# A change to a kernel

A Trainium2 kernel in raw Bass. Each change is traced through the code before it is run; then its result is given, and at the end why.

## The inputs

From the reference program:

~~~python
D_MODEL = 1024
BATCH = 1
SEQ = 256
DEPTH = 2
N_EVEN = (DEPTH + 1) // 2
N_ODD = DEPTH // 2
MIX_WIDTH = D_MODEL
HEAD_DIM = 64
GMLP_GROUPS = 4
GMLP_CHUNK = 128
GMLP_DIM = MIX_WIDTH // 2 // GMLP_GROUPS
GMLP_WIDTH = GMLP_GROUPS * GMLP_DIM
MOBA_HEADS = (MIX_WIDTH // 2) // HEAD_DIM
MOBA_WIDTH = MOBA_HEADS * HEAD_DIM
MOBA_BLOCK = 256
MOBA_TOPK = 3
MOBA_Q_BLOCK = 64
ROPE_THETA = 500000.0
ROPE_DIM = HEAD_DIM // 4
SB_HEADS = MIX_WIDTH // HEAD_DIM
SB_Q_BLOCK = 128
PEER_HEADS = 8
PEER_NKEYS = 128
PEER_NEXPERTS = PEER_NKEYS * PEER_NKEYS
PEER_DKEY = 256
PEER_TOPK = 16
PEER_TOKEN_CHUNK = 128
EVEN_IN = 2 * GMLP_WIDTH + 3 * MOBA_WIDTH
ODD_IN = 3 * SB_HEADS * HEAD_DIM
EPS = 1e-6
kernel_name = "hybrid_gmlp_moba_stickbreak_peer"
_drawn_inputs = setup_inputs
def setup_inputs(seed: int = 0) -> dict:
    key = jax.random.key(seed)
    ks = jax.random.split(key, 20)
    nrm = jax.random.normal
    f32 = jnp.float32
    D = D_MODEL
    return {
        "x": nrm(ks[0], (BATCH, SEQ, D), f32),
        "c": nrm(ks[1], (BATCH, D), f32),
        "w_mod": nrm(ks[2], (DEPTH, D, 6 * D), f32) * (0.5 * D ** -0.5),
        "b_mod": nrm(ks[3], (DEPTH, 6 * D), f32) * 0.02,
        "norm_mix": 1.0 + 0.02 * nrm(ks[4], (DEPTH, D), f32),
        "norm_ffn": 1.0 + 0.02 * nrm(ks[5], (DEPTH, D), f32),
        "even_w_in": nrm(ks[6], (N_EVEN, D, EVEN_IN), f32) * D ** -0.5,
        "gmlp_v_gain": 1.0 + 0.02 * nrm(ks[7], (N_EVEN, GMLP_GROUPS, GMLP_DIM), f32),
        "gmlp_w_s": nrm(ks[8], (N_EVEN, GMLP_GROUPS, GMLP_CHUNK, GMLP_CHUNK), f32) * GMLP_CHUNK ** -0.5,
        "gmlp_b_s": 1.0 + 0.02 * nrm(ks[9], (N_EVEN, GMLP_GROUPS, GMLP_CHUNK), f32),
        "moba_q_gain": 1.0 + 0.02 * nrm(ks[10], (N_EVEN, HEAD_DIM), f32),
        "moba_k_gain": 1.0 + 0.02 * nrm(ks[11], (N_EVEN, HEAD_DIM), f32),
        "even_w_out": nrm(ks[12], (N_EVEN, MIX_WIDTH, D), f32) * MIX_WIDTH ** -0.5,
        "odd_w_in": nrm(ks[13], (N_ODD, D, ODD_IN), f32) * D ** -0.5,
        "odd_w_out": nrm(ks[14], (N_ODD, MIX_WIDTH, D), f32) * MIX_WIDTH ** -0.5,
        "peer_w_q": nrm(ks[15], (DEPTH, D, PEER_HEADS * PEER_DKEY), f32) * D ** -0.5,
        "peer_subkeys": nrm(ks[16], (DEPTH, PEER_HEADS, 2, PEER_NKEYS, PEER_DKEY // 2), f32) * (PEER_DKEY // 2) ** -0.5,
        "peer_u": nrm(ks[17], (DEPTH, PEER_NEXPERTS, D), f32) * D ** -0.5,
        "peer_v": nrm(ks[18], (DEPTH, PEER_NEXPERTS, D), f32),
    }
def setup_inputs(seed=0):
    import zlib
    import numpy as np
    out = dict(_drawn_inputs(seed))
    spreads = {}
    factors = {'gmlp_v_gain': 4.157, 'gmlp_b_s': 3.329, 'moba_q_gain': 5.358, 'moba_k_gain': 5.675}
    for name, (base, spread) in spreads.items():
        noise = np.random.default_rng([zlib.crc32(name.encode()), seed]).standard_normal(out[name].shape)
        drawn = base * np.exp(spread * noise) if base else spread * noise
        out[name] = __import__('jax').numpy.asarray(drawn.astype(out[name].dtype))
    for name, factor in factors.items():
        out[name] = (out[name] * factor).astype(out[name].dtype)
    return out
~~~

## The kernel

This version passes the check below. Parts that the changes do not touch are left out, as marked.

~~~python
from contextlib import ExitStack
import numpy as np
import concourse.bass as bass
from concourse import mybir
D, T, P = 1024, 256, 128
C = D // P
TT = T // P
HEADS, TOPK, NKEYS = 8, 16, 128
SLOTS = HEADS * TOPK
MODC = 6 * C
HALF = NKEYS // 2
GROUP, STEP = 4, 8
STEPS = T // STEP
EVEN_T, ODD_T, OUT_T, WQ_T = 20, 24, 8, 16
GM = 4
LAYERS = 2
ROPE_HALF, HEAD = 8, 64
EPS = 1e-6
NEG = -1e30
RAW = 4
MOD_FIRST, MOD_MIX, MOD_WQ, MOD_ALL = C, 20, 4, LAYERS * MODC // 2
BEFORE_D = MOD_FIRST + MOD_MIX + MOD_WQ
class Count:
    def __init__(self):
        self.n = 0
    def add(self, k=1):
        self.n += k
        return self.n
class Body:
    def __init__(self, eng, sem):
        self.eng, self.sem, self.n = eng, sem, 0
    def seq(self, ins):
        self.n += 1
        ins.then_inc(self.sem, 1)
        self.wait()
    def go(self, ins):
        self.n += 1
        ins.then_inc(self.sem, 1)
    def wait(self, back=0):
        self.eng.wait_ge(self.sem, self.n - back)
    def end(self):
        self.eng.sem_clear(self.sem)
        self.n = 0
class Tile:
    def __init__(self, first, dyn=0):
        self.st, self.dyn = first, dyn
        self.slot, self.pair = first % RAW, first % 2
    def count(self, k=0):
        return self.st + k + self.dyn
    def loaded(self):
        return 16 * (self.st // RAW + 1) + (16 // RAW) * self.dyn
    def has(self, k):
        return self.st >= k or not isinstance(self.dyn, int)
def program(nc, A, O):
    f32, f32r, u32, bf16 = mybir.dt.float32, mybir.dt.float32r, mybir.dt.uint32, mybir.dt.bfloat16
    ALU, ACT, AX = mybir.AluOpType, mybir.ActivationFunctionType, mybir.AxisListType
    ctx = ExitStack()
    with ctx:
        def sb(name, shape, dt=f32):
            return ctx.enter_context(nc.sbuf_tensor(name, shape, dt))
        def sem(name):
            return ctx.enter_context(nc.semaphore(name))
        arena = sb("arena", [P, NKEYS * T])
# ... lines 64 to 73 left out
        iota8 = sb("iota8", [P, NKEYS, STEP], bf16)
        ident, ones, iota = sb("ident", [P, P]), sb("ones", [P, P]), sb("iota", [P, P])
        kept_c = nc.dram_tensor("kept_c", (1, D), f32, kind="Internal").ap()
        modv = sb("modv", [P, LAYERS, MODC])
# ... lines 78 to 82 left out
        gainA = sb("gainA", [P, C])
        small = sb("small", [P, 64])
        def carve(at):
            place = [at]
# ... lines 87 to 117 left out
        assert at_high[0] <= 30720
        subk = carve(30720)[0](2 * HEADS, P)
        AFTER_NORM = NKEYS * T // 2 + 2 * C * T + 2 * T
        scores = carve(AFTER_NORM)[0](HEADS, TT, 2, P)
        qT = carve(AFTER_NORM + 4096)[0](2 * HEADS, T)
        high, at_high = carve(AFTER_NORM + 4096)
        cur, cur2 = high(TT, 2, P), high(TT, 2, P)
        v16, i16 = high(TT, 2, TOPK), high(TT, 2, TOPK, dt=u32)
        cand, cand2 = high(TT, TOPK, TOPK), high(TT, TOPK, TOPK)
        best, pos = high(TT, TOPK), high(TT, TOPK, dt=u32)
        posA, posB = high(TT, TOPK, dt=u32), high(TT, TOPK, dt=u32)
        keys, places = high(TT, 2, TOPK), high(TT, 2, TOPK)
        eq, picked = high(TT, TOPK, TOPK), high(TT, TOPK)
        bestS, keyI, keyJ = high(TT, HEADS, TOPK), high(TT, HEADS, TOPK), high(TT, HEADS, TOPK)
        ssum = high(TT, HEADS)
        rest = high(T)
        assert at_high[0] <= 30720
        ysb = carve(NKEYS * T // 2)[0](TT, D)
        bank = [ctx.enter_context(nc.psum_tensor(f"bank{b}", [P, 512], f32)) for b in range(8)]
        def stream_bank(t):
            return bank[4 + t.slot][:, 0:T]
        def norm_bank(k):
            return bank[0 if k == 2 else 2]
        const_in, mix_in, subk_in = sem("const_in"), sem("mix_in"), sem("subk_in")
# ... lines 142 to 151 left out
        exp_c, c_ready, c_kept, c_back = sem("exp_c"), sem("c_ready"), sem("c_kept"), sem("c_back")
# ... lines 153 to 159 left out
        z_ln, sp_ready, cum_ready = sem("z_ln"), sem("sp_ready"), sem("cum_ready")
        cur_ready, cur_used, picks_ready, keys_done = (sem(n) for n in (
            "cur_ready", "cur_used", "picks_ready", "keys_done"))
        sc_ready, sc_used, best_ready, bexp, gates_ready, routeT = (sem(n) for n in (
            "sc_ready", "sc_used", "best_ready", "bexp", "gates_ready", "routeT"))
# ... lines 165 to 172 left out
                n += tiles
                a += tiles if by == "a" else 0
            base.append(b)
            acts.append(ae)
        SRC = [{"proj": A["even_in"], "out": A["even_out"]}, {"proj": A["odd_in"], "out": A["odd_out"]}]
        MHI = 2 * C + 1
        block = ctx.enter_context(nc.Block())
        @block.sync
        def _(sp):
            def load(t, src):
                if t.has(RAW):
                    sp.wait_ge(lo_done, t.count(1 - RAW))
                sp.dma_start(raw[:, t.slot, :], src).then_inc(raw_in[t.slot], 16)
            def load_all(src, first, count, body=RAW):
                with sp.Fori(0, count // body) as i:
                    for s in range(body):
                        load(Tile(first + s, i * body), src[i * body + s])
            sp.dma_start(cact, A["c"].broadcast_to([P, D])).then_inc(c_in, 16)
            def load_mod(q):
                if q >= 4:
                    sp.wait_ge(mod_used, 2 * (q - 3))
                sp.dma_start(modw[:, q % 4, :, :], A["w_mod"][q]).then_inc(mod_first_in[q % 4], 16)
            for q in range(4):
                load_mod(q)
            for dst, name in ((xT[:, :, :], "xT"), (norms[:, :, :, :], "norms"), (bmod[:, :, :], "bmod"),
                              (ident[:, :], "ident"), (ones[:, :], "ones"), (iota[:, :], "iota")):
                sp.dma_start(dst, A[name]).then_inc(const_in, 16)
            for l in range(LAYERS):
                b = base[l]
                proj, out = SRC[l]["proj"], SRC[l]["out"]
                if l == 0:
                    for q in range(4, MOD_FIRST):
                        load_mod(q)
                for s in range(RAW):
                    load(Tile(b["proj"] + s), proj[s])
                if l:
                    sp.wait_ge(x_ready, 16)
                mix = [(maskKQ, "maskKQ"), (negU, "negU"), (negones, "negones")] if l else [
                    (vg.rearrange("p a b -> p (a b)"), "v_gain"), (bs.rearrange("p a b -> p (a b)"), "b_s"),
                    (wsT, "wsT"), (gmask, "gmask"), (blk64, "blk64"), (rotM, "rotM"), (ropeC, "ropeC"),
                    (ropeS, "ropeS"), (maskQK, "maskQK"), (small[:, 0:2], "qk_gain")]
                for dst, name in mix:
                    src = A[name].broadcast_to([P, GM * P]) if name in ("v_gain", "b_s") else A[name]
                    sp.dma_start(dst, src).then_inc(mix_in, 16)
                sp.dma_start(subk, A["subkeys"][l]).then_inc(subk_in, 16)
                for s in range(RAW, EVEN_T if l == 0 else ODD_T):
                    load(Tile(b["proj"] + s), proj[s])
                load_all(out, b["out"], OUT_T)
                load_all(A["w_q"][l], b["wq"], WQ_T)
                load_all(A["u"][l], b["u"], NKEYS)
                load_all(A["v"][l], b["v"], NKEYS)
            sp.wait_ge(x_ready, 32)
            sp.dma_start(O["y"], xT[:, :, :]).then_inc(out_done, 16)
            sp.wait_ge(out_done, 16)
        MIX0, MIX1 = 16 * 10, 16 * 13
        @block.gpsimd
        def _(pool):
            def load_mod(q, dyn=0):
                pool.wait_ge(mod_used, 2 * (q - 3 + dyn))
                pool.dma_start(modw[:, q % 4, :, :], A["w_mod"][q + dyn]).then_inc(mod_in[q % 4], 16)
            body = Body(pool, pool_own)
            def pick_keys(l):
                shape = [P, TT, TOPK, TOPK]
                row = iota[:, 0:TOPK].unsqueeze(1).unsqueeze(1).broadcast_to(shape)
                with pool.Fori(0, HEADS) as i:
                    pool.wait_ge(picks_ready, HEADS * l + 1 + i)
                    for q, key in enumerate((keyI, keyJ)):
                        body.seq(pool.tensor_tensor(eq, row, places[:, :, q, :].unsqueeze(3).broadcast_to(shape),
                                                    ALU.subtract))
                        body.seq(pool.tensor_scalar(eq, eq, 0.0, None, ALU.is_equal))
                        body.seq(pool.tensor_tensor(eq, eq, keys[:, :, q, :].unsqueeze(2).broadcast_to(shape),
                                                    ALU.mult))
                        n = TOPK // 2
                        while n > 1:
                            body.seq(pool.tensor_tensor(eq[:, :, :, 0:n], eq[:, :, :, 0:n], eq[:, :, :, n:2 * n],
                                                        ALU.add))
                            n //= 2
                        body.seq(pool.tensor_tensor(picked, eq[:, :, :, 0], eq[:, :, :, 1], ALU.add))
                        ins = pool.tensor_copy(key[:, :, bass.ds(i, 1), :].squeeze(2), picked)
                        if q == 0:
                            body.seq(ins)
                        else:
                            ins.then_inc(keys_done, 1)
                    body.end()
            pool.wait_ge(c_ready, 1)
            pool.dma_start(kept_c, cact[0:1, :]).then_inc(c_kept, 16)
            with pool.Fori(0, (MOD_MIX + MOD_WQ) // 4) as i:
                for s in range(4):
                    load_mod(MOD_FIRST + s, 4 * i)
            pick_keys(0)
            pool.wait_ge(tile_done, base[0]["v"] + HALF)
            pool.wait_ge(c_kept, 16)
            pool.dma_start(cact, kept_c.broadcast_to([P, D])).then_inc(c_back, 16)
            with pool.Fori(0, (MOD_ALL - BEFORE_D) // 4) as i:
                for s in range(4):
                    load_mod(BEFORE_D + s, 4 * i)
            pick_keys(1)
        @block.scalar
        def _(act):
            own = Count()
            def hi(t):
                act.wait_ge(raw_in[t.slot], t.loaded())
                if t.has(2):
                    act.wait_ge(tile_done, t.count(-1))
                act.activation(whi[:, t.pair, :], raw[:, t.slot, :], ACT.Copy).then_inc(hi_done, 1)
            def evac(t, out, func=ACT.Copy, scale=1.0):
                act.wait_ge(tile_done, t.count(1))
                src = stream_bank(t)
                if len(out.shape) == 3:
                    src = src.rearrange("p (a b) -> p a b", a=TT)
                act.activation(out, src, func, scale=scale).then_inc(act_evac, 1)
            def square(k, c):
                if k:
                    act.wait_ge(x_ready, 8 * (k - 1) + c + 1)
                act.activation(sq[:, c, :], xT[:, c, :], ACT.Square).then_inc(sq_ready, 1)
            def power(out, src, scale, done):
                act.activation(out, src, ACT.Ln, bias=eps[:, 0:1], scale=scale).then_inc(act_own, 1)
                act.wait_ge(act_own, own.add())
                act.activation(out, out, ACT.Exp, scale=-0.5).then_inc(done, 1)
            def norm(l, w):
                k, sh = 2 * l + w, 3 * C * w
                act.preload_act_table_set("natural_log_exp_and_others")
                act.wait_ge(ss_ready, k + 1)
                power(rs, norm_bank(k)[:, 0:T], 1.0 / D, rs_ready)
                for c in range(C):
                    act.wait_ge(h_ready, 8 * k + c + 1)
                    act.activation(mhi[:, c, :], hf[:, c, :], ACT.Identity,
                                   bias=modv[:, l, sh + c:sh + c + 1]).then_inc(mhi_ready, 1)
            act.preload_act_table_set("natural_log_exp_and_others")
            act.wait_ge(c_in, 16)
            act.activation(junk, cact, ACT.Exp, scale=-1.0).then_inc(act_own, 1)
            act.wait_ge(act_own, own.add())
            act.activation(junk, junk, ACT.Ln, bias=1.0).then_inc(act_own, 1)
            act.wait_ge(act_own, own.add())
            act.activation(junk, junk, ACT.Exp, scale=-1.0).then_inc(exp_c, 1)
            act.wait_ge(const_in, 16 * 6)
            act.wait_ge(eps_ready, 1)
            for c in range(C):
                square(0, c)
            for l in range(LAYERS):
                b = base[l]
                if l:
                    for c in range(C):
                        square(2, c)
                norm(l, 0)
                pj = b["proj"]
                outs = []
                if l == 0:
                    outs += [(gv[:, :, g, :], ACT.Gelu_apprx_tanh, 1.0) for g in range(GM)]
                    outs += [(uT[:, g, :], ACT.Gelu_apprx_tanh, 1.0) for g in range(GM)]
                pairs = 4 if l == 0 else 8
                for p in range(pairs):
                    q_to = qk_raw if l == 0 else qk
                    outs += [(q_to[:, p % 2, 0, :], ACT.Copy, 0.125 if l else 1.0), (q_to[:, p % 2, 1, :], ACT.Copy, 1.0),
                             (vbuf[:, p % 2, :, :], ACT.Copy, 1.0)]
                first = len(outs) - 3 * pairs
                if l:
                    act.preload_act_table_set("natural_log_exp_and_others")
                def step(s):
                    if s < len(outs):
                        hi(Tile(pj + s))
                    if 2 <= s < len(outs) + 2:
                        k = s - 2 - first
                        if k >= 6:
                            act.wait_ge(y_ready, 4 * l + k // 3 - 1)
                        evac(Tile(pj + s - 2), *outs[s - 2])
                for s in range(first + 3):
                    step(s)
                    if l == 0 and s == 6:
                        act.wait_ge(gvar, 1)
                        power(small[:, 16:24], small[:, 8:16], 1.0 / P, gsd)
                for p in range(pairs):
                    s, e = first + 3 * p + 3, 4 * l + p + 1
# ... lines 346 to 386 left out
                def wq(s, dyn, lag=True):
                    hi(Tile(b["wq"] + s, dyn))
                    if lag:
                        evac(Tile(b["wq"] + s - 2, dyn), qT[:, s - 2 + dyn, :])
# ... lines 391 to 395 left out
                for s in range(WQ_T - 2, WQ_T):
                    evac(Tile(b["wq"] + s), qT[:, s, :])
                for h in range(HEADS):
                    act.wait_ge(sc_ready, HEADS * l + h + 1)
                    act.activation(scores[:, h, :, :, :].rearrange("p a b c -> p (a b c)"), bank[h % 4][:, :],
                                   ACT.Copy).then_inc(sc_used, 1)
                def u_step(s, dyn, lag=True):
                    hi(Tile(b["u"] + s, dyn))
                    if lag:
                        evac(Tile(b["u"] + s - 2, dyn), arena[:, bass.ds((s - 2) * T + dyn * T, T)],
                             ACT.Gelu_apprx_tanh)
                def next_head(h):
                    act.wait_ge(cur_used, HEADS * l + h)
                    act.activation(cur, scores[:, bass.ds(h, 1), :, :, :].squeeze(1), ACT.Copy).then_inc(cur_ready, 1)
                act.wait_ge(sc_used, HEADS * (l + 1))
                act.activation(cur, scores[:, 0, :, :, :], ACT.Copy).then_inc(cur_ready, 1)
                for s in range(8):
# ... lines 413 to 440 left out
        def _(dve):
            own = Count()
            def seq(ins):
                ins.then_inc(dve_own, 1)
                dve.wait_ge(dve_own, own.add())
            def lo(t):
                dve.wait_ge(hi_done, t.count(1))
                dve.tensor_tensor(wlo[:, t.pair, :], raw[:, t.slot, :], whi[:, t.pair, :].bitcast(f32),
                                  ALU.subtract).then_inc(lo_done, 1)
            def mod_rows(q, col, dyn=0, rows=(0, 1)):
                if q < MOD_FIRST:
                    dve.wait_ge(mod_first_in[q % 4], 16 * (q // 4 + 1))
                elif rows[0] == 0:
                    dve.wait_ge(mod_in[q % 4], 16 * ((q - MOD_FIRST) // 4 + 1) + 4 * dyn)
                for r in rows:
                    if q or r:
                        dve.wait_ge(mod_used, 2 * (q + dyn) + r)
                    dve.scalar_tensor_tensor(junk, modw[:, q % 4, r, :], 1.0, cact, ALU.mult, ALU.mult,
                                             accum_out=col[:, r:r + 1]).then_inc(mod_used, 1)
            def mod_add(a, b_, src):
                seq(dve.tensor_tensor(modv[:, :, :].rearrange("p a b -> p (a b)")[:, a:b_], src[:, a:b_],
                                      bmod[:, :, :].rearrange("p a b -> p (a b)")[:, a:b_], ALU.add))
            def mod_col(q):
                return modt[:, 2 * q:2 * q + 2]
# ... lines 465 to 479 left out
            dve.wait_ge(const_in, 16 * 6)
            dve.tensor_scalar(eps[:, :], ones[:, 0:1], EPS, None, ALU.mult).then_inc(eps_ready, 1)
            dve.tensor_copy(iota8[:, :, :], iota[:, :].unsqueeze(2).broadcast_to([P, NKEYS, STEP]))
            dve.wait_ge(exp_c, 1)
# ... lines 484 to 489 left out
            for l in range(LAYERS):
# ... lines 491 to 495 left out
                def step(s):
                    if s < (EVEN_T if l == 0 else ODD_T):
                        lo(Tile(pj + s))
                    if mods and s >= 2:
                        q = mods.pop(0)
                        mod_rows(q, mod_col(q))
                if l == 0:
# ... lines 503 to 508 left out
                    seq(dve.tensor_tensor(gsq, gvf, gvf, ALU.mult))
                    dve.tensor_reduce(small[:, 8:16], gsq, AX.X, ALU.add).then_inc(gvar, 1)
                    step(6)
                    step(7)
                    dve.wait_ge(gsd, 1)
                    seq(dve.tensor_tensor(vn.rearrange("p a b c -> p (a b) c"), gvf,
                                          small[:, 16:24].unsqueeze(2).broadcast_to([P, 8, P]), ALU.mult))
                    dve.tensor_tensor(vn, vn, vg.unsqueeze(1).broadcast_to([P, TT, GM, P]),
                                      ALU.mult).then_inc(vn_ready, 1)
# ... lines 518 to 532 left out
                for p in range(pairs):
                    s, e = first + 3 * p + 3, 4 * l + p + 1
                    step(s)
                    if l == 0:
                        step(s + 1)
                        dve.wait_ge(qsd, p + 1)
                        for r in range(2):
                            ins = dve.scalar_tensor_tensor(qn[:, r, :], qk_raw[:, p % 2, r, :], small[:, r:r + 1],
                                                           rstd[:, r, :], ALU.mult, ALU.mult)
                        ins.then_inc(qn_ready, 1)
# ... lines 543 to 549 left out
                        step(s + 2)
                        mx, rsum = small[:, 32:36], small[:, 36:40]
                        SEG = ((0, P), (P, 384))
                        dve.wait_ge(z_ready, e)
# ... lines 554 to 568 left out
                                                        None, ALU.mult)
                        ins.then_inc(p_ready, 1)
                    else:
                        step(s + 1)
                        dve.wait_ge(z_ln, p + 1)
                        for h in range(2):
                            dve.scalar_tensor_tensor(st_[:, h, :], bank[h][:, 0:384], 0.0, pr[:, h, :], ALU.max,
                                                     ALU.add).then_inc(sp_ready, 1)
                        step(s + 2)
                assert not mods
                if l == 0:
                    dve.wait_ge(mod_used, 2 * (MOD_FIRST + MOD_MIX))
                    mod_add(2 * C, MODC, modt)
                dve.wait_ge(mhi_ready, MHI * l + C + 1)
                dve.tensor_tensor(mlo[:, :, :], yT, mhi[:, :, :].bitcast(f32), ALU.subtract).then_inc(m_ready, 1)
                for s in range(OUT_T + 2):
                    if s < OUT_T:
                        lo(Tile(b["out"] + s))
                    if s >= 2:
                        t, c = Tile(b["out"] + s - 2), s - 2
                        dve.wait_ge(tile_done, t.count(1))
                        dve.scalar_tensor_tensor(xT[:, c, :], stream_bank(t), modv[:, l, 2 * C + c:2 * C + c + 1],
                                                 xT[:, c, :], ALU.mult, ALU.add).then_inc(x_ready, 1)
                norm(l, 1)
                if l == 0:
                    for s in range(2 * MOD_WQ):
                        lo(Tile(b["wq"] + s))
                        q = MOD_FIRST + MOD_MIX + s // 2
                        mod_rows(q, mod_col(q), rows=(s % 2,))
                with dve.Fori(2 * MOD_WQ // 4 if l == 0 else 0, WQ_T // 4) as i:
                    for s in range(4):
                        lo(Tile(b["wq"] + s, 4 * i))
                body = Body(dve, dve_body)
                dve.wait_ge(sc_used, HEADS * (l + 1))
                with dve.Fori(0, HEADS) as i:
                    tiles = [Tile(b["u"] + s, 8 * i) for s in range(8)]
                    def lists(op, items, used=None):
                        n = len(items)
                        for k, item in enumerate(items):
                            body.wait(n - 1 if n <= body.n else 0)
                            ins = op(*item)
                            ins.then_inc(used, 1) if used is not None and k == n - 1 else body.go(ins)
                    def top8(c1, c2, top, idx):
                        return dve.max(top[:, 0:8], c1)
                    def drop8(c1, c2, top, idx):
                        return dve.match_replace(c2, top[:, 0:8], c1, -3e38)
                    def place8(c1, c2, top, idx):
                        return dve.max_index(idx[:, 0:8], top[:, 0:8], c1)
                    def next8(c1, c2, top, idx):
                        return dve.max(top[:, 8:16], c2)
                    def place16(c1, c2, top, idx):
                        return dve.max_index(idx[:, 8:16], top[:, 8:16], c2)
                    four = [(cur[:, a, q, :], cur2[:, a, q, :], v16[:, a, q, :], i16[:, a, q, :])
                            for a in range(TT) for q in range(2)]
                    two = [(cand[:, a, :, :].rearrange("p a b -> p (a b)"),
                            cand2[:, a, :, :].rearrange("p a b -> p (a b)"), best[:, a, :], pos[:, a, :])
                           for a in range(TT)]
                    dve.wait_ge(cur_ready, HEADS * l + 1 + i)
                    lo(tiles[0])
                    for item in four:
                        body.go(top8(*item))
                    lo(tiles[1])
                    lists(drop8, four)
                    lo(tiles[2])
                    for item in four:
                        ins = place8(*item)
                    ins.then_inc(cur_used, 1)
                    lo(tiles[3])
                    lists(next8, four)
                    lo(tiles[4])
                    lists(place16, four)
                    body.wait()
                    body.seq(dve.tensor_tensor(cand, v16[:, :, 0, :].unsqueeze(3).broadcast_to([P, TT, TOPK, TOPK]),
                                               v16[:, :, 1, :].unsqueeze(2).broadcast_to([P, TT, TOPK, TOPK]),
                                               ALU.add))
                    lo(tiles[5])
                    for item in two:
                        body.go(top8(*item))
                    lists(drop8, two)
                    lo(tiles[6])
                    for item in two:
                        place8(*item)
                    lists(next8, two)
                    lo(tiles[7])
                    lists(place16, two)
                    dve.wait_ge(keys_done, HEADS * l + i)
                    dve.tensor_copy(keys, i16)
                    body.wait()
                    body.go(dve.tensor_scalar(posA, pos, 4, None, ALU.logical_shift_right))
                    body.go(dve.tensor_scalar(posB, pos, TOPK - 1, None, ALU.bitwise_and))
                    body.go(dve.tensor_copy(bestS[:, :, bass.ds(i, 1), :].squeeze(2), best))
                    body.wait(1)
                    dve.tensor_copy(places[:, :, 0, :], posA)
                    dve.tensor_copy(places[:, :, 1, :], posB).then_inc(picks_ready, 1)
                    body.wait()
                    body.end()
                bshape = [P, TT, HEADS, TOPK]
                seq(dve.tensor_copy(ssum, bestS[:, :, :, 0]))
                dve.tensor_tensor(bestS, bestS, ssum.unsqueeze(3).broadcast_to(bshape),
                                  ALU.subtract).then_inc(best_ready, 1)
                dve.wait_ge(bexp, l + 1)
                seq(dve.tensor_reduce(ssum, bestS, AX.X, ALU.add))
                seq(dve.reciprocal(ssum, ssum))
                dve.tensor_tensor(bestS, bestS, ssum.unsqueeze(3).broadcast_to(bshape),
                                  ALU.mult).then_inc(gates_ready, 1)
                dve.wait_ge(routeT, l + 1)
                seq(dve.tensor_copy(slotI[:, 0:T], bank[2][:, 0:T]))
                dve.tensor_copy(slotI[:, T:T + STEP], slotI[:, 0:STEP])
                dve.tensor_copy(route[:, 0, :], bank[2][:, T:2 * T])
                seq(dve.tensor_copy(route[:, 1, :], bank[3][:, 0:T]))
                seq(dve.tensor_tensor(rest, bank[3][:, 0:T], route[:, 1, :], ALU.subtract))
                seq(dve.tensor_copy(route[:, 2, :], rest))
                seq(dve.tensor_tensor(rest, rest, route[:, 2, :], ALU.subtract))
                seq(dve.tensor_copy(route[:, 3, :], rest))
                def first_keys(k, dyn=0):
                    if k >= 2 or not isinstance(dyn, int):
                        dve.wait_ge(w_done, 128 * l + 2 * (k - 1) + 2 * dyn)
                    t0 = STEP * (k if k <= STEPS else k - STEPS) + STEP * dyn
                    shape = [P, NKEYS, STEP]
                    dve.tensor_tensor(oneI[:, k % 2, :, :], iota8[:, :, :],
                                      slotI[:, bass.ds(t0, STEP)].unsqueeze(1).broadcast_to(shape),
                                      ALU.is_equal).then_inc(oneI_done, 1)
                def second_keys(k, dyn, half):
                    n = STEPS * (2 * l + half) + k
                    if n or not isinstance(dyn, int):
                        dve.wait_ge(gJ_done, 3 * n + 3 * dyn)
                    shape = [P, HALF, STEP]
                    row = route[:, 0, bass.ds(STEP * k + STEP * dyn, STEP)].unsqueeze(1).broadcast_to(shape)
                    body.go(dve.tensor_tensor(isJ[:, :, :], iota8[:, HALF * half:HALF * (half + 1), :], row,
                                              ALU.is_equal))
                def gated(k, dyn, half):
                    n = STEPS * (2 * l + half) + k
                    body.wait()
                    if n >= 2 or not isinstance(dyn, int):
                        dve.wait_ge(w_done, 2 * (n - 1) + 2 * dyn)
                    for part in range(3):
                        g = route[:, 1 + part, bass.ds(STEP * k + STEP * dyn, STEP)]
                        dve.tensor_tensor(gJ[:, k % 2, part, :, :], isJ[:, :, :],
                                          g.unsqueeze(1).broadcast_to([P, HALF, STEP]), ALU.mult).then_inc(gJ_done, 1)
                def weigh(g, dyn, half):
                    total = l * 128 + 64 * half + g
                    dve.wait_ge(w_done, total + 1 + dyn)
                    t0 = g * GROUP + GROUP * dyn
                    part = arena[:, HALF * T * half:HALF * T * (half + 1)].rearrange("p (j t) -> p t j", t=T)
                    part = part[:, bass.ds(t0, GROUP), :]
                    w = bank[total % 2][:, 0:GROUP * HALF].rearrange("p (t j) -> p t j", t=GROUP)
                    dve.tensor_tensor(part, w, part, ALU.mult).then_inc(w_used, 1)
                def body_b(i, first):
                    for s in range(4):
                        if s % 2 == 0:
                            second_keys(s // 2, 2 * i, 0)
                        else:
                            first_keys((s + 1) // 2, 2 * i)
                        lo(Tile(b["u"] + HALF + s, 4 * i))
                        if s % 2 == 0:
                            gated(s // 2, 2 * i, 0)
                        if first and s == 1:
                            dve.wait_ge(act_evac, acts[l]["u"] + HALF)
                        if not (first and s == 0):
                            weigh(s - 1, 4 * i, 0)
                    body.end()
                first_keys(0)
                body_b(0, True)
                with dve.Fori(1, 16) as i:
                    body_b(i, False)
                def g_lo(t, j):
                    dve.wait_ge(ghi_done, j + 1)
                    dve.tensor_tensor(glo[:, t.pair, :], arena[:, bass.ds((j - 128 * l) * T, T)],
                                      ghi[:, t.pair, :].bitcast(f32), ALU.subtract).then_inc(glo_done, 1)
                def body_c(i, first):
                    for s in range(4):
# ... lines 740 to 759 left out
                def body_d(dyn, between=lambda s: None):
                    for s in range(16):
                        t = Tile(b["v"] + HALF + s, dyn)
                        g_lo(t, 128 * l + HALF + s + dyn)
                        lo(t)
                        between(s)
# ... lines 766 to 785 left out
        def _(pe):
# ... lines 787 to 809 left out
            def sum_square(k, c):
                pe.wait_ge(sq_ready, 8 * k + max(c + 1, 2))
                ins = pe.matmul(norm_bank(k)[:, 0:T], ones[:, :], sq[:, c, :], start=c == 0, stop=c == C - 1)
                if c == C - 1:
                    ins.then_inc(ss_ready, 1)
            pe.wait_ge(const_in, 16 * 6)
            for l in range(LAYERS):
# ... lines 817 to 826 left out
                def step(s):
                    if s >= tiles:
                        return
                    if s >= 4:
                        pe.wait_ge(act_evac, ae + s - 3)
                    weights(Tile(pj + s), swap=(l == 0 and s < GM) or (s >= first and (s - first) % 3 == 2))
# ... lines 833 to 865 left out
                            pe.wait_ge(ya_ready, 1)
                        else:
                            pe.wait_ge(a_ready, 2 * p)
                        for h, hd in enumerate(heads):
                            z = bank[h]
                            pe.matmul(z[:, 0:P], q[hd, 0:P], k[hd, 0:P], start=True, stop=False,
                                      skip_group_check=True)
                            pe.matmul(z[:, 0:P], ident[:, :], maskQK, start=False, stop=False,
                                      skip_group_check=True)
                            pe.matmul(z[:, P:384], q[hd, P:T], k[hd, :], start=False, stop=False,
                                      skip_group_check=True)
                            ins = pe.matmul(z[:, T:384], ident[:, :], maskQK, start=False, stop=True,
                                            skip_group_check=True)
                        ins.then_inc(z_ready, 1)
                        step(s + 2)
                        pe.wait_ge(p_ready, p + 1)
                        for h in range(2):
                            for r in range(3):
                                ins = pe.transpose(bank[h][:, r * P:(r + 1) * P], pr[:, h, r * P:(r + 1) * P],
                                                   ident[:, :])
                            ins.then_inc(pT_ready, 1)
                    else:
                        pe.wait_ge(act_evac, ae + s - 1)
                        pe.wait_ge(a_ready, 2 * (e - 1))
                        for h, hd in enumerate(heads):
                            z = bank[h]
                            pe.matmul(z[:, 0:T], k[hd, 0:P], q[hd, :], start=True, stop=False,
                                      skip_group_check=True)
                            pe.matmul(z[:, 0:P], ident[:, :], maskKQ, start=False, stop=False,
                                      skip_group_check=True)
                            pe.matmul(z[:, T:384], k[hd, P:T], q[hd, P:T], start=False, stop=False,
                                      skip_group_check=True)
                            ins = pe.matmul(z[:, T:384], ident[:, :], maskKQ, start=False, stop=True,
                                            skip_group_check=True)
                        ins.then_inc(z_ready, 1)
                        step(s + 1)
                        for h in range(2):
                            z, sp_ = bank[h], st_[:, h, :]
                            pe.wait_ge(sp_ready, 2 * p + h + 1)
                            pe.matmul(z[:, 0:T], negU, sp_[:, 0:T], start=False, stop=False, skip_group_check=True)
                            pe.matmul(z[:, P:T], negones, sp_[:, T:384], start=False, stop=False,
                                      skip_group_check=True)
                            pe.matmul(z[:, T:384], negU, sp_[:, T:384], start=False, stop=True,
                                      skip_group_check=True).then_inc(cum_ready, 1)
                        step(s + 2)
                    pe.wait_ge(y_ready, e - 1) if e > 1 else None
                    for h, hd in enumerate(heads):
                        pe.wait_ge(a_ready, 2 * (e - 1) + h + 1)
                        yo = bank[2]
                        pe.matmul(yo[hd, 0:T], v[:, 0, hd], aT[:, h, 0:T], start=True, stop=False,
                                  skip_group_check=True)
                        ins = pe.matmul(yo[hd, P:T], v[:, 1, hd], aT[:, h, T:384], start=False, stop=True,
                                        skip_group_check=True)
                    ins.then_inc(yp_ready, 1)
                pe.wait_ge(m_ready, 5 * l + 3)
                for s in range(OUT_T):
                    if s >= 4:
                        pe.wait_ge(x_ready, 16 * l + s - 3)
                    weights(Tile(b["out"] + s))
                    if s >= 6:
                        sum_square(2 * l + 1, 2 * (s - 6))
                        sum_square(2 * l + 1, 2 * (s - 6) + 1)
                for c in range(4, C):
                    sum_square(2 * l + 1, c)
                pe.wait_ge(m_ready, 5 * l + 5)
                def ring(name, s, dyn):
                    pe.wait_ge(act_evac, acts[l][name] + s - 3 + dyn)
                    weights(Tile(b[name] + s, dyn))
                with pe.Fori(0, WQ_T // 4) as i:
                    for s in range(4):
                        ring("wq", s, 4 * i)
                pe.wait_ge(act_evac, acts[l]["u"])
                pe.wait_ge(subk_in, 16 * (l + 1))
                for h in range(HEADS):
                    if h >= 4:
                        pe.wait_ge(sc_used, HEADS * l + h - 3)
                    for a in range(TT):
                        for q in range(2):
                            r = (2 * a + q) * P
                            ins = pe.matmul(bank[h % 4][:, r:r + P], qT[:, 2 * h + q, a * P:(a + 1) * P],
                                            subk[:, 2 * h + q, :], start=True, stop=True)
                    ins.then_inc(sc_ready, 1)
                with pe.Fori(0, HALF // 4) as i:
                    for s in range(4):
                        ring("u", s, 4 * i)
                pe.wait_ge(keys_done, HEADS * (l + 1))
                for a in range(TT):
                    for src, at in ((keyI, 0), (keyJ, T)):
                        pe.transpose(bank[2][:, at + a * P:at + (a + 1) * P],
                                     src[:, a, :, :].rearrange("p a b -> p (a b)"), ident[:, :])
                pe.wait_ge(gates_ready, l + 1)
                for a in range(TT):
                    ins = pe.transpose(bank[3][:, a * P:(a + 1) * P], bestS[:, a, :, :].rearrange("p a b -> p (a b)"),
                                       ident[:, :])
                ins.then_inc(routeT, 1)
                def onehot_product(g, dyn, half, half_dyn=0):
                    total = l * 128 + 64 * half + g
                    if g % 2 == 0:
                        k = STEPS * half + g // 2
                        pe.wait_ge(oneI_done, (2 * STEPS + 1) * l + k + 1 + half_dyn)
                        pe.wait_ge(gJ_done, 3 * (2 * STEPS * l + k + 1) + 3 * half_dyn)
                    if total >= 2 or not isinstance(dyn, int):
                        pe.wait_ge(w_used, total - 1 + dyn)
                    two = (g // 2) % 2
                    for k in range(GROUP):
                        out, at = bank[total % 2][:, HALF * k:HALF * (k + 1)], GROUP * (g % 2) + k
                        for part in range(3):
                            ins = pe.matmul(out, oneI[:, two, :, at], gJ[:, two, part, :, at],
                                            start=part == 0, stop=part == 2)
                    ins.then_inc(w_done, 1)
                def body_b(i):
                    for s in range(4):
                        ring("u", HALF + s, 4 * i)
                        onehot_product(s, 4 * i, 0, 2 * i)
                body_b(0)
                with pe.Fori(1, 16) as i:
                    body_b(i)
                def v_tile(s, dyn, start=False, stop=False):
                    t = Tile(b["v"] + s, dyn)
                    vs = [slice(512 * h, 512 * h + 512) for h in range(2)]
                    ts_ = [slice(a * P, (a + 1) * P) for a in range(TT)]
                    pe.wait_ge(hi_done, t.count(1))
                    pe.wait_ge(ghi_done, 128 * l + s + 1 + dyn)
                    for a in range(TT):
                        for h in range(2):
                            pe.matmul(bank[4 + 2 * a + h][:, :], ghi[:, t.pair, ts_[a]], whi[:, t.pair, vs[h]],
                                      start=start, stop=False, skip_group_check=True)
                    pe.wait_ge(glo_done, 128 * l + s + 1 + dyn)
                    for a in range(TT):
                        for h in range(2):
                            pe.matmul(bank[4 + 2 * a + h][:, :], glo[:, t.pair, ts_[a]], whi[:, t.pair, vs[h]],
                                      start=False, stop=False, skip_group_check=True)
                    pe.wait_ge(lo_done, t.count(1))
                    for a in range(TT):
                        for h in range(2):
                            ins = pe.matmul(bank[4 + 2 * a + h][:, :], ghi[:, t.pair, ts_[a]],
                                            wlo[:, t.pair, vs[h]], start=False, stop=stop, skip_group_check=True)
                    return ins.then_inc(tile_done, 1)
                def body_c(i, start):
                    for s in range(4):
                        v_tile(s, 4 * i, start and s == 0)
                        onehot_product(s, 4 * i, 1, 2 * i)
                pe.wait_ge(act_evac, acts[l]["u"] + NKEYS)
                body_c(0, True)
                with pe.Fori(1, 16) as i:
                    body_c(i, False)
                with pe.Fori(16, 31) as i:
                    for s in range(4):
                        v_tile(s, 4 * i)
                for s in range(4):
                    ins = v_tile(NKEYS - 4 + s, 0, False, s == 3)
                for c in range(C):
                    for a in range(TT):
                        if c == 0:
                            pe.wait_ge(y_copied, 4 * l + 2 * a + 1)
                            pe.wait_ge(w_used, 128 * (l + 1))
                        if c == 4:
                            pe.wait_ge(y_copied, 4 * l + 2 * a + 2)
                        at = T * (c % 2) + a * P
                        ins = pe.transpose(bank[c // 2][:, at:at + P], ysb[:, a, c * P:(c + 1) * P], ident[:, :])
                    if c % 2:
                        ins.then_inc(yT_ready, 1)
def constants():
    f = np.float32
    r = np.arange(P)
    q = r % HEAD
    ident = np.eye(P, dtype=f)
    inv = (500000.0 ** (-np.arange(ROPE_HALF, dtype=f) / ROPE_HALF)).astype(f)
    ang = np.arange(T, dtype=f)[None, :] * inv[q % ROPE_HALF][:, None]
    roped = (q < 2 * ROPE_HALF)[:, None]
    rot = np.zeros((P, P), f)
# ... lines 1037 to 1041 left out
    return {
        "ident": ident, "ones": np.ones((P, P), f), "iota": np.tile(r.astype(f), (P, 1)),
        "blk64": (r[:, None] // HEAD == r[None, :] // HEAD).astype(f), "rotM": rot,
        "ropeC": np.where(roped, np.cos(ang), 1).astype(f), "ropeS": np.where(roped, np.sin(ang), 0).astype(f),
        "negU": -(r[:, None] >= r[None, :]).astype(f), "negones": -np.ones((P, P), f),
        "maskKQ": np.where(r[:, None] >= r[None, :], NEG, 0).astype(f),
        "maskQK": np.where(r[None, :] > r[:, None], NEG, 0).astype(f),
        "gmask": (r[:, None] <= r[None, :]).astype(f),
    }
def kernel(**inputs):
# ... lines 1052 to 1055 left out
    def tiles(w):
        return pack(w.reshape(C, P, -1, P).transpose(2, 1, 0, 3)).reshape(-1, P, D)
    def by_pair(w, starts, width):
        return [w[:, s + P * p:s + P * (p + 1)] for p in range(width // P) for s in starts]
# ... lines 1060 to 1064 left out
    data = {
# ... lines 1066 to 1071 left out
        "w_q": np.stack([tiles(w) for w in x["peer_w_q"]]),
        "subkeys": pack(x["peer_subkeys"].transpose(0, 4, 1, 2, 3)).reshape(LAYERS, P, 2 * HEADS, P),
        "u": np.stack([pack(u.reshape(P, P, C, P).transpose(1, 3, 2, 0)).reshape(NKEYS, P, D)
                       for u in x["peer_u"]]),
# ... lines 1076 to 1081 left out
    A = {n: nc.dram_tensor(f"in_{n}", a.shape, mybir.dt.float32, kind="ExternalInput").ap() for n, a in data.items()}
    O = {"y": nc.dram_tensor("out_y", (P, C, T), mybir.dt.float32, kind="ExternalOutput").ap()}
# ... lines 1084 to 1088 left out
~~~

## The check

Each version is built for the chip and then run in the instruction-level simulator with its race detector on. The run must end, and the outputs must be finite and agree with the reference within bounds. A version can fail by a data race, a semaphore race, a deadlock, NaN or inf, wrong values, a read of memory that it has not written, or a refusal by the build. The simulator fills memory that was never written with NaN and refuses most reads of bytes that still belong to an earlier tile. The race detector takes semaphore waits and drains, with what follows from them, as order. Queue order serves between TensorE's matmuls and transposes, except in the row-tile case below; on another engine it does not order a compute instruction's write after an earlier compute instruction's read, whatever the distance. It also counts as data races, when nothing orders them, two engines on one PSUM bank and 32-partition quadrant, reads included; two matmuls from different row tiles of one tiling mode into one bank and quadrant; and two Pool instructions in which different Q7 cores both read or both write the same 16 partitions, the cores being counted from each operand's start partition. A wait on an engine's compute instruction covers its earlier compute instructions. Most reads of SBUF or PSUM bytes last written under another tensor's name are refused, padding included.

## Change 1, to the kernel above

~~~diff
--- before.py
+++ after.py
@@ -255,6 +255,7 @@
                             ins.then_inc(keys_done, 1)
                     body.end()
             pool.wait_ge(c_ready, 1)
+            pool.tensor_copy(small[:, 48:49], ones[:, 0:1]).then_inc(keys_done, 1)
             pool.dma_start(kept_c, cact[0:1, :]).then_inc(c_kept, 16)
             with pool.Fori(0, (MOD_MIX + MOD_WQ) // 4) as i:
                 for s in range(4):
@@ -651,7 +652,7 @@
                     lists(next8, two)
                     lo(tiles[7])
                     lists(place16, two)
-                    dve.wait_ge(keys_done, HEADS * l + i)
+                    dve.wait_ge(keys_done, HEADS * l + 1 + i)
                     dve.tensor_copy(keys, i16)
                     body.wait()
                     body.go(dve.tensor_scalar(posA, pos, 4, None, ALU.logical_shift_right))
@@ -948,7 +949,7 @@
                 with pe.Fori(0, HALF // 4) as i:
                     for s in range(4):
                         ring("u", s, 4 * i)
-                pe.wait_ge(keys_done, HEADS * (l + 1))
+                pe.wait_ge(keys_done, HEADS * (l + 1) + 1)
                 for a in range(TT):
                     for src, at in ((keyI, 0), (keyJ, T)):
                         pe.transpose(bank[2][:, at + a * P:at + (a + 1) * P],
~~~

### Trace

1. Hunk 1 adds a Pool `tensor_copy` of `ones[:, 0:1]` into `small[:, 48:49]`, `keys_done` +1, after `pool.wait_ge(c_ready, 1)`.
Hunk 2 moves the VectorE wait from `HEADS * l + i` to `HEADS * l + 1 + i`.
Hunk 3 moves the TensorE wait from `HEADS * (l + 1)` to `HEADS * (l + 1) + 1`.

2. Operands of the copy. Both are f32 SBUF, `[P, 1]`, starting at partition 0, and neither is in PSUM. `ones` is `[P, P]` and `small` is `[P, 64]`, so column 48 is in bounds. The copy is legal for Pool, and each Q7 core serves its own 16 partitions.

3. Is `ones` written before the read? Its writer is the sync DMA in the group of six with `.then_inc(const_in, 16)`. Pool never waits on `const_in`; it has only `c_ready`. The increment of `c_ready` is in a left-out line. What is printed: VectorE runs `dve.wait_ge(const_in, 16 * 6)`, then the `eps` op, then `iota8`, then `dve.wait_ge(exp_c, 1)`. The chain on ScalarE that ends in `exp_c` puts exp(-ln(1+exp(-c))) in `junk`, which is the sigmoid factor. A ready `cact` needs it multiplied in, and that comes after the `exp_c` wait, where lines 484 to 489 are left out. VectorE would then have passed 96 on `const_in`, the full count of all six DMAs, before it raises `c_ready`. The order DMA, VectorE wait, `c_ready`, Pool read follows from semaphores. This rests on the increment sitting there, which the printed lines suggest strongly but do not show.

4. Does column 48 of `small` collide? Printed uses are `small[:, 0:2]` (DMA of `qk_gain`, then scalars), 8:16, 16:24, 32:36 and 36:40. None reaches 48. Nothing printed reads 48, so no stale value matters. Lines 554 to 568 are left out and could touch `small`; the printed names there, `mx` and `rsum`, stop at 40. `small` is its own `sb` tensor, not a carve of the arena, so no other name covers those bytes.

5. The count of `keys_done`. Before: 0 at the start, 8 after layer 0, 16 after layer 1. After: 1 from the copy, then head h of layer l completes at 8l + h + 2. So 2 for layer 0 head 0, 9 for head 7, 10 for layer 1 head 0, 17 at the end.

6. VectorE waits, by hand. They guard `dve.tensor_copy(keys, i16)` and `places` against Pool still reading the previous head. l=0, i=0: needs 1, given by the copy; no earlier head exists. i=1: needs 2, head 0 done. i=4: needs 5, head 3 done. i=7: needs 8, head 6 done. l=1, i=0: needs 9, all of layer 0. l=1, i=7: needs 16, head 6 of layer 1. Each trip demands exactly the old event.

7. TensorE waits: layer 0 needs 9, layer 1 needs 17. Both equal the last head's increment, so `keyI` and `keyJ` are complete before the transposes.

8. Could a different increment meet a wait? If the copy's +1 could land after head 0's increment, then a count of 1 would be ambiguous. Both come from Pool. Head 0 does many `body.seq` operations, each waiting on `pool_own`; a wait on an engine's compute instruction covers its earlier compute instructions, so the copy is complete before the first `picked` copy issues. The increments are ordered 1, 2, 3. `pool_own` is not touched by the copy, so `body.end()` clears the same count as before.

9. Deadlock? The copy waits only on `c_ready`, which Pool already needed. VectorE reaches its first `keys_done` wait much later, and Pool's copy depends on nothing from that point. After it, Pool waits on `mod_used` and `picks_ready`, as before. For i=1 VectorE waits for head 0, which needs `picks_ready` 1, raised at the end of trip 0. No cycle forms.

10. Neighbours of the copy. The next Pool instruction, the DMA of `cact[0:1, :]` to `kept_c`, shares no byte with `ones` or `small`. VectorE may contend for the shared port pair; the Trainium skill's SBUF page describes that as one side blocking, which costs time and not values.

11. Weighing. The extra increment is matched by +1 in both printed waits, and every trip keeps its old meaning. The riskiest new access is Pool's read of `ones`, closed by `dve.wait_ge(const_in, 16 * 6)` ahead of the `c_ready` producer, with a small remainder for unseen lines. The forecast is a pass.

Verdict before the run: it passes the check (chance of passing: 92 in 100).

### Result

The version passed the check.

## Why change 1 passed

A near version failed with a data race:

~~~text
RaceCondition: Single-core race (core 0)
WRITE(arena) without proper synchronization with prior op WRITE(arena) which is Pool instruction #5, but this WRITE is only synchronized with Pool instructions through #4. The current op is SDMA packets on HWDGE queue of SP (qSPDynamicHW) engines 0,1,2,3,4,5,6,7,8,9,10,11,12,13,14,15 (#25 on engine 0).
Prior Instruction I-577 :  PL TensorCopy wait:S[c_ready]>=1 out=[dt.float32@arena_set+28032:[[32768, 128], [1, 32]]] in=[dt.float32@ones_set:[[128, 128], [1, 32]]]  update:S[keys_done]++1
[cut]
~~~

From that version to this one:

~~~diff
--- before.py
+++ after.py
@@ -256,5 +256,5 @@
                     body.end()
             pool.wait_ge(c_ready, 1)
-            pool.tensor_copy(picked.rearrange("p a b -> p (a b)"), ones[:, 0:TT * TOPK]).then_inc(keys_done, 1)
+            pool.tensor_copy(small[:, 48:49], ones[:, 0:1]).then_inc(keys_done, 1)
             pool.dma_start(kept_c, cact[0:1, :]).then_inc(c_kept, 16)
             with pool.Fori(0, (MOD_MIX + MOD_WQ) // 4) as i:
~~~

The easiest place to break was the destination of the added Pool copy. It runs right after `pool.wait_ge(c_ready, 1)`, and nothing printed makes SP's layer 0 constant loads wait for it.

The near version wrote `picked`, which `high` carves from the arena. From `AFTER_NORM + 4096` = 25088, the carves before it add 2944 elements, giving 28032, the offset in the message. An SP load also writes arena bytes and was ordered with Pool only through #4, while the copy is #5. The message's rule decides: two writes need order between them. Its text is cut: it names the arena but not the carve that the DMA writes; likely it is an SP load into another carve over those bytes. The copy's `keys_done` increment is no help to the layer 0 loads, since SP has no `keys_done` wait and the `mod_used` increments that it waits for before them come ahead of VectorE's first `keys_done` wait.

This version writes `small[:, 48:49]`. `small = sb("small", [P, 64])` is a tensor of its own, and its printed uses end at column 40, so the SP load into `small[:, 0:2]` misses column 48.

The count stays right because both waits rise by one: `HEADS * l + 1 + i` and `HEADS * (l + 1) + 1`. Each Pool head needs many `body.seq` waits before its own increment, so the copy's increment comes first.

On a chip. No chip run of this version is shown, and a pass in the simulator leaves that open.

The trace in hindsight. The forecast was right. Step 4 decided it: column 48 is unused in the printed code and `small` is no carve of the arena. Steps 5 to 8 recount correctly: after head h of layer l the value is 8l + h + 2, so 9 and 17 at the two TensorE waits, and 16 at the last VectorE wait. One sentence of step 6, "Each trip demands exactly the old event", and its echo in step 11 are false for layer 0, trip 0: the old wait for 0 demanded nothing, and the new one demands the copy, as step 6 itself says earlier. This is harmless, since the copy depends on nothing from that point. Step 3 rested on the left-out increment of `c_ready`, and step 4 on left-out lines that might use `small`; the passing run reports no race at either place, which settles both doubts for the simulator. Step 11 named the read of `ones` as riskiest, whereas the near version's run shows the written bytes were the sharper risk; step 4 had covered those.

To carry over. When an early instruction is added only to raise a semaphore, check every other writer and reader of its destination bytes, carves of a shared arena and DMA loads included, and then check that each wait on that semaphore rises by the same count.
